# A change to a kernel

A Trainium2 kernel in raw Bass. Each change is traced through the code before it is run; then its result is given, and at the end why.

## The inputs

From the reference program:

~~~python
D_MODEL = 1024
BATCH = 1
SEQ = 512
DEPTH = 2
HEAD_DIM = 64
BLOCK = 128
A_Q_HEADS = 8
A_KV_HEADS = 2
A_WINDOW = 128
B_Q_HEADS = 8
B_KV_HEADS = 2
CMP_LEN = 32
CMP_STRIDE = 16
CMP_HIDDEN = 128
SLC_LEN = 64
N_SLC = 16
N_LOCAL_SLC = 2
B_WINDOW = 512
D_FF = 2816
CONV_WIDTH = 3
ROPE_THETA = 10000.0
EPS = 1e-6
TINY = 1e-30
A_WIDTH = A_Q_HEADS * HEAD_DIM
A_KV_WIDTH = A_KV_HEADS * HEAD_DIM
B_WIDTH = B_Q_HEADS * HEAD_DIM
B_KV_WIDTH = B_KV_HEADS * HEAD_DIM
N_NSA_GATES = 3 * B_Q_HEADS
IN_SIZES = (A_WIDTH, A_KV_WIDTH, A_KV_WIDTH,
            B_WIDTH, B_KV_WIDTH, B_KV_WIDTH, B_KV_WIDTH, B_KV_WIDTH, B_KV_WIDTH, B_KV_WIDTH,
            N_NSA_GATES, D_MODEL, D_MODEL)
IN_COLS = sum(IN_SIZES)
N_A_LAYERS = DEPTH // 2
N_B_LAYERS = DEPTH - N_A_LAYERS
DN_HEADS = 8
DN_HEAD_DIM = D_MODEL // DN_HEADS
DN_WIDTH = DN_HEADS * DN_HEAD_DIM
CONV_K = 4
DN_CHUNK = 64
DA_HEADS = 8
DA_HEAD_DIM = D_MODEL // (2 * DA_HEADS)
DA_V_DIM = 2 * DA_HEAD_DIM
Q_BLOCK = 128
def setup_inputs(seed=0):
    out = dict(first_inputs(seed))
    for name, value in second_inputs(seed + 1).items():
        if name != "x":
            out[name + "_2"] = value
    return out
def setup_inputs(seed=0):
    import zlib
    import numpy as np
    out = dict(_drawn_inputs(seed))
    spreads = {}
    factors = {'cmp_b1': 3.075,
     'ffn_conv_b': 3.242,
     'a_norm_w_2': 6.255,
     'b_lambda_2': 7.12,
     'b_subln_w_2': 6.424}
    for name, (base, spread) in spreads.items():
        noise = np.random.default_rng([zlib.crc32(name.encode()), seed]).standard_normal(out[name].shape)
        drawn = base * np.exp(spread * noise) if base else spread * noise
        out[name] = __import__('jax').numpy.asarray(drawn.astype(out[name].dtype))
    for name, factor in factors.items():
        out[name] = (out[name] * factor).astype(out[name].dtype)
    return out
~~~

## The kernel

This version passes the check below. Parts that the changes do not touch are left out, as marked.

~~~python
from contextlib import ExitStack, contextmanager
import math
import numpy as np
import concourse.bass as bass
from concourse import mybir
F32 = mybir.dt.float32
I32 = mybir.dt.int32
U32 = mybir.dt.uint32
F32R = mybir.dt.float32r
ALU = mybir.AluOpType
ACT = mybir.ActivationFunctionType
AX = mybir.AxisListType.X
P = 128
T = 512
NT = T // P
D = 1024
KD = D // P
LAYERS = 2
HD = 64
R = 8
HIGHS = 2
# ... lines 22 to 29 left out
SCALE = HD ** -0.5
# ... lines 31 to 34 left out
PAD = FIRST_SLOTS - LAYERS * sum(S_LAYER)
# ... lines 36 to 71 left out
        self.eng, self.settled, self.old, self.new = eng, settled, old, new
# ... lines 73 to 79 left out
    def step(self, mark=None, ch=None, inc=1):
        ch = ch or self.chief
        self.n[ch] = self.n.get(ch, 0) + inc
        if mark:
            self.new.marks[self.tag + mark] = {ch: (self.n[ch], [name for name, _ in self.loops])}
        return inc
# ... lines 86 to 88 left out
    def value(self, ch, n, loops, back=None):
# ... lines 90 to 105 left out
    def at(self, mark, of=None, back=None, first=False):
        counts = self.old.marks.get(self.tag + mark) or self.old.marks.get(mark)
        if counts is None:
            return 1
        ch = of or next(iter(counts))
        n, loops = counts[ch]
        return self.value(ch, n, [] if first else loops, back)
    def so_far(self, ch=None):
        ch = ch or self.chief
        return self.value(ch, self.n[ch], [name for name, _ in self.loops])
    def following(self, ch, plus=1):
# ... lines 117 to 135 left out
        for ch, n in self.n.items():
# ... lines 137 to 142 left out
def build(nc, ins, out, old, new):
    ctx = ExitStack()
    with ctx:
        def sb(name, shape, dt=F32):
            return ctx.enter_context(nc.sbuf_tensor(name, shape, dt))
        def semaphore(name):
            return ctx.enter_context(nc.semaphore(name))
        pe_done, act_done, dve_done, pool_done = (semaphore(n) for n in ("pe_done", "act_done", "dve_done", "pool_done"))
        slot_used = semaphore("slot_used")
        weights_cast, weights_split = semaphore("weights_cast"), semaphore("weights_split")
        settled = semaphore("settled")
        const_in, positions_in, gains_in, small_in, result_out = (
            semaphore(n) for n in ("const_in", "positions_in", "gains_in", "small_in", "result_out"))
        x_in = [semaphore(f"x_in{k}") for k in range(KD)]
        rows_gathered, rows_scattered, rows_written = (
            [semaphore(f"{n}{i}") for i in range(2)] for n in ("rows_gathered", "rows_scattered", "rows_written"))
        rows_back = [semaphore(f"rows_back{t}") for t in range(NT)]
        slot_in = [semaphore(f"slot_in{r}") for r in range(R)]
        expert_in = [[semaphore(f"expert_in{m}_{p}") for p in range(SLOTS_JOB)] for m in range(2)]
        (expert_used, expert_cast, expert_split, rows_turned, rows_high, rows_low, gate_silu, hidden_made,
         hidden_turned, hidden_high, hidden_low, output_out, gather_number, scatter_number) = (
            [semaphore(f"{n}{m}") for m in range(2)]
# ... lines 165 to 167 left out
        psum = ctx.enter_context(nc.psum_tensor("psum", [P, 8, 512], F32))
        const = sb("const", [P, CC_COLS])
        def cc(name):
            return const[:, CC[name][0]:CC[name][1]]
        ident, ones, perm = cc("ident"), cc("ones"), cc("perm")
# ... lines 173 to 188 left out
        ring_r = nc.alloc_sbuf_tensor_at("ring_rounded", [P, R * D], F32R, offset=nc.sbuf_base - 4 * R * D) \
            .rearrange("p (a c) -> p a c", a=R)
        x = sb("x", [P, KD, T])
        ARENA = 37464
        arena = sb("arena", [P, ARENA])
        arena_start = nc.sbuf_base - 4 * ARENA
        def rounded(name, part):
            tiles, cols = part.shape[1:]
            twin = nc.alloc_sbuf_tensor_at(name, [P, tiles * cols], F32R, offset=arena_start + 4 * part.offset)
            return twin.rearrange("p (a c) -> p a c", a=tiles)
        used = [0]
        def take(*dims):
# ... lines 201 to 204 left out
            part = arena[:, start:start + n]
            if len(dims) > 1:
                letters = "abcd"[:len(dims)]
                part = part.rearrange(f"p ({' '.join(letters)}) -> p {' '.join(letters)}",
# ... lines 209 to 216 left out
        sq = sigb
# ... lines 218 to 226 left out
        cosT, sinT, rs = take(T), take(T), take(T)
# ... lines 228 to 246 left out
        highs = rounded("highs", arena[:, ARENA - HIGHS * D:].rearrange("p (a c) -> p a c", a=HIGHS))
# ... lines 248 to 257 left out
        def two_highs(name, part):
            both_ = rounded(name, part.rearrange("p (a b) t -> p a (b t)", b=2))
            return [both_[:, i, :] for i in range(2)]
# ... lines 261 to 284 left out
        xh = rounded("x_part0", take(KD, T))
        xl = [rounded(f"x_low{k}", (take(T) if k < 4 else z_slot(k)).unsqueeze(1))[:, 0] for k in range(KD)]
        late = arena[:, late_start:late_start + 8 * T].rearrange("p (a t) -> p a t", t=T)
        kd_b, vb_b, X_b = ([take(T), late[:, 2 * n], late[:, 2 * n + 1]] for n in range(3))
        K_b, T1_b, tg_b = ([take(T) for _ in range(n)] for n in (3, 2, 2))
        lt_b, M_b = ([take(T), late[:, 6 + n]] for n in range(2))
        K0_b, dm_b, osq_b = (take(T) for _ in range(3))
# ... lines 292 to 295 left out
        zo_high = [rounded(f"zo_high{g}", q_of(g).unsqueeze(1))[:, 0] for g in range(DH)]
        zo_low = [rounded(f"zo_low{g}", z_of(g).unsqueeze(1))[:, 0] for g in range(DH)]
# ... lines 298 to 302 left out
        def z_done(h, i):
            return [n for n, k in Z_STEPS.get(h, [[]] * 12)[i] if k == KD - 1]
        def norm_bank(m):
            return 4 + m % 4 if m < 12 else (4, 5, 3, 2)[m - 12]
        assert used[0] <= ARENA - HIGHS * D
        used[0] = 0
        sq3 = take(KD, T)
        kda = take(KD, T)
        vda = take(NT, D)
        qda = take(KD, T)
        oda = take(KD, T)
        osq = take(KD, T)
        xlow3 = take(KD, T)
        pda = take(6, T)
        ptd = take(2, T)
        rs3 = take(T)
# ... lines 319 to 326 stand in the diff
        sq4 = ehigh[:, 0:4].rearrange("p a (b t) -> p (a b) t", t=T)
        htm = ehigh[:, 4:8]
        yt = ehigh[:, 8:12]
        y2 = ew[:, 0:8].rearrange("p (a b) c -> p a b c", b=2)
        rs4 = ew[:, 8, 0:T]
        lg = take(NT, 36)
        rt_all = take(6 * NT, 32)
        rt = [rt_all[:, NT * i:NT * i + NT] for i in range(6)]
        rc = take(24, NT)
# ... lines 336 to 351 left out
        ew_r, ehigh_r = ([rounded(f"{name}_r{p}", part[:, p:p + 1])[:, 0] for p in range(SLOTS_JOB)]
                         for name, part in (("ew", ew), ("ehigh", ehigh)))
        xT_high_r, xT_low_r, hT_high_r, hT_low_r = (rounded(n, v) for n, v in (
# ... lines 355 to 360 left out
        CHAIN = [(j, kind, qt, [k for k in (qt - 1, qt) if k >= 0] if kind == "A" else list(range(qt + 1)))
                 for j in range(4) for qt in range(NT) for kind in ("A", "cmp", "slc", "win")]
        NP = len(CHAIN)
        KEYS = {"A": 0, "slc": 1, "win": 2}
        def bank_of_tile(r):
            return r if r < 5 else (r - 5) % 4
        def bank_before(r):
            return r - 5 if r < 9 else r - 4
        LAST_PAIR_LAST = (0, 1, 2, 4, 5, 6, 3, 7)
# ... lines 370 to 382 stand in the diff
            _, kind, _, kts = CHAIN[p]
            return NC if kind == "cmp" else P * len(kts)
        @blk.sync
        def _(sp):
            seq = Sequence(sp, settled, old, new, "dma_const", "dma_pos", "dma_gains", "dma_x", "dma_out", "dma_small")
            apart = SM["gains"][1]
            sp.dma_start(small[:, 0:apart], ins["small"][0][:, 0:apart]).then_inc(gains_in, 16)
            for k in range(KD):
                sp.dma_start(x[:, k, :], ins["xT"][:, k, :]).then_inc(x_in[k], 16)
# ... lines 392 to 399 left out
            for r in range(4, R):
# ... lines 401 to 403 left out
            def used(turn, r):
                sp.wait_ge(slot_used, turn * R + (r + 1))
            def fill(i0, i1):
                with sp.Fori(i0, i1) as i:
                    for r in range(R):
                        used(i, r)
                        sp.dma_start(ring[:, r, :], wstream[bass.ds(i * R + r, 1)]
                                     .rearrange("o p n -> (o p) n")).then_inc(slot_in[r], 16)
            def fill_experts(m):
# ... lines 413 to 423 left out
                first = expert(0)
# ... lines 425 to 456 left out
        def _(pool):
            seq = Sequence(pool, settled, old, new, "pool", "dma_g0", "dma_g1", "dma_y0", "dma_y1")
            pool.sem_inc(pool_done, seq.step(inc=16))
# ... lines 460 to 512 left out
            def at(table):
                return bass.IndirectOffsetOnAxis(ap=table, axis=0)
            for m in ("m0", "m1"):
                pool.wait_ge(dve_done, seq.at(f"{m}.start"))
                pool.sem_inc(settled, 1)
# ... lines 518 to 524 left out
                pool.wait_ge(slot_used, seq.at(f"{m}.ex.begin.pe", of="slot"))
# ... lines 526 to 530 left out
                def number(dst, table, job, numbered):
                    pool.sem_inc(settled, 1)
                    pool.tensor_copy(dst.bitcast(I32), table[:, bass.ds(job, 1)].bitcast(I32)).then_inc(numbered, 1)
                    pool.wait_ge(numbered, job + 1)
                    pool.sem_inc(settled, 1)
# ... lines 536 to 565 left out
        def _(pe):
            seq = Sequence(pe, settled, old, new, "pe", "slot", "split_pe")
            pe.sem_inc(pe_done, seq.step(inc=64))
            pe.sem_inc(slot_used, seq.step(ch="slot", inc=R))
# ... lines 570 to 575 left out
            def slot():
# ... lines 577 to 579 left out
            def weights():
                c = seq.n["slot"]
                pe.wait_ge(weights_split, seq.following("split_pe"))
                seq.step(ch="split_pe")
                return highs[:, c % HIGHS, :], ring_r[:, c % R, :]
            def product(acc, lhs, rhs, start, stop):
                pe.matmul(acc, lhs[0], rhs[0], start=start, stop=False)
                pe.matmul(acc, lhs[0], rhs[1], start=False, stop=False)
                return pe.matmul(acc, lhs[1], rhs[0], start=False, stop=stop)
            def tile(stage, r, src, drained=act_done, first=None):
                if r >= 4:
                    pe.wait_ge(drained, seq.at(f"{stage}.d{r - 4}"))
                w = [v.rearrange("p (k c) -> p k c", c=P) for v in weights()]
                for k in range(KD):
                    if r == 0 and first:
                        pe.wait_ge(dve_done, seq.at(f"{first}.lo{k}"))
                    mm = product(psum[:, r % 4, :], [v[:, k, :] for v in w],
                                 [v[:, k, :] for v in src], k == 0, k == KD - 1)
                mm.then_inc(slot_used, seq.step(f"{stage}.t{r}", ch="slot"))
# ... lines 599 to 638 left out
            def idle_products(n, bank):
                for _ in range(n):
                    pe.matmul(psum[:, bank, :], ones, const[:, 0:512], start=True, stop=True)
# ... lines 642 to 676 left out
            for l in range(LAYERS):
              with seq.layer(l):
# ... lines 679 to 744 left out
                def turn(p):
                    _, kind, qt, kts = CHAIN[p]
# ... lines 747 to 757 left out
                def weigh(p):
                    j, kind, qt, kts = CHAIN[p]
                    cols_out = slice(0, P) if kind == "A" else slice(P, 2 * P)
                    first, last = kind in ("A", "cmp"), kind in ("A", "win")
# ... lines 762 to 1147 left out
            pe.sem_inc(settled, 1)
# ... lines 1149 to 1152 left out
            def scores2(u):
                hd_, qt = u // 4, u % 4
                if qt == 0:
                    pe.wait_ge(act_done, seq.at(f"qk.d{2 * hd_ + 1}"))
                if u >= 2:
                    pe.wait_ge(act_done, seq.at(f"a{u - 2}.e"))
                for s_ in range(2):
                    dims = slice(HD * s_, HD * s_ + HD)
                    pe.matmul(psum[:, 2 * (u % 2) + s_, 0:(qt + 1) * P], qda[dims, hd_, qt * P:(qt + 1) * P],
                              kda[dims, hd_, 0:(qt + 1) * P], start=True, stop=True) \
                        .then_inc(pe_done, seq.step(f"a{u}.S"))
            for r in range(2 * FIRST_HEADS):
                if r == 2 * FIRST_HEADS - 1:
                    pe.wait_ge(act_done, seq.at("qk.d3"))
# ... lines 1167 to 1172 left out
                w = [v.rearrange("p (k c) -> p k c", c=P) for v in weights()]
                for k in range(KD):
                    mm = product(psum[:, bank_of[r], :], [v[:, k, :] for v in w], [v[:, k, :] for v in x_parts],
                                 k == 0, k == KD - 1)
                mm.then_inc(slot_used, seq.step(f"qk.t{r}", ch="slot"))
            fill_weights = []
            def fill_step(i):
                n, k = i // KD, i % KD
                if k == 0:
                    pe.wait_ge(act_done, seq.at(f"qk.d{2 * FIRST_HEADS + n - 2}"))
                    fill_weights[:] = [v.rearrange("p (k c) -> p k c", c=P) for v in weights()]
                mm = product(psum[:, (5, 7)[n % 2], :], [v[:, k, :] for v in fill_weights],
                             [v[:, k, :] for v in x_parts], k == 0, k == KD - 1)
                if k == KD - 1:
                    mm.then_inc(slot_used, seq.step(f"qk.t{2 * FIRST_HEADS + n}", ch="slot"))
            def turn2(u):
                pe.wait_ge(dve_done, seq.at(f"a{u}.p"))
                if u:
                    pe.wait_ge(act_done, seq.at(f"a{u - 1}.t"))
                for i in range(u % 4 + 1):
                    mm = pe.transpose(psum[:, 4, i * P:(i + 1) * P], pda[:, 2 * (u % 3), i * P:(i + 1) * P], ident)
                mm.then_inc(pe_done, seq.step(f"a{u}.T"))
            def weigh2(u):
# ... lines 1196 to 1211 stand in the diff
                    scores2(u + 2)
                steps = list(range(done, done + FILL[u]))
# ... lines 1214 to 1232 stand in the diff
        def _(act):
            seq = Sequence(act, settled, old, new, "act", "dma_h0", "dma_h1", "dma_b0", "dma_b1", "dma_b2", "dma_b3", "cast", "stream_act")
            seq.step(ch="stream_act", inc=R)
            act.sem_inc(act_done, seq.step(inc=64))
            for mi in range(2):
                act.sem_inc(output_out[mi], 1)
            def meet(stage):
                seq.note(f"{stage}.begin.act")
                act.wait_ge(act_done, seq.so_far())
                act.wait_ge(pe_done, seq.at(f"{stage}.begin.pe"))
                act.wait_ge(slot_used, seq.at(f"{stage}.begin.pe", of="slot"))
                act.wait_ge(dve_done, seq.at(f"{stage}.begin.dve"))
            def cast_weights(passed_over=0):
                r, value = seq.arrival("stream_act")
                act.wait_ge(slot_in[r], value)
                act.wait_ge(slot_used, seq.following("stream_act", -1 - passed_over))
                act.activation(highs[:, r % HIGHS, :], ring[:, r, :], ACT.Copy) \
                    .then_inc(weights_cast, seq.step(ch="cast"))
                seq.step(ch="stream_act")
            def high(stage, k, dst, src):
                act.wait_ge(dve_done, seq.at(f"{stage}.h{k}"))
                act.activation(dst[:, k, :], src[:, k, :], ACT.Copy) \
                    .then_inc(act_done, seq.step(f"{stage}.hi{k}"))
            def highs_of(stage, dst, src):
                for k in range(KD):
                    act.activation(dst[:, k, :], src[:, k, :], ACT.Copy) \
                        .then_inc(act_done, seq.step(f"{stage}.hi{k}"))
            def logs_and_exponentials():
                act.preload_act_table_set("natural_log_exp_and_others")
            def first_weights(high):
                for dst in high:
                    r, value = seq.arrival("stream_act")
                    act.wait_ge(slot_in[r], value)
                    act.activation(dst, ring[:, r, :], ACT.Copy) \
                        .then_inc(weights_cast, seq.step(ch="cast"))
                    seq.step(ch="stream_act")
            def highs_and_squares(stage, arrived, gain):
                for k in range(KD):
                    arrived(k)
                    act.activation(oab8_r[:, k, :], x[:, k, :], ACT.Copy, scale=gain[:, k:k + 1]) \
                        .then_inc(act_done, seq.step(f"{stage}.hi{k}"))
                    act.activation(sq[:, k, :], x[:, k, :], ACT.Square).then_inc(act_done, seq.step(f"{stage}.sq{k}"))
            def rstd(stage, div=D, eps="eps", bank=7):
                act.wait_ge(pe_done, seq.at(f"{stage}.ss"))
                act.activation(rs, psum[:, bank, :], ACT.Ln, bias=cc(eps), scale=1.0 / div) \
                    .then_inc(act_done, seq.step(f"{stage}.ln"))
                act.wait_ge(act_done, seq.so_far())
                act.activation(rs, rs, ACT.Exp, scale=-0.5).then_inc(act_done, seq.step(f"{stage}.rs"))
# ... lines 1281 to 1283 left out
            for l in range(LAYERS):
              with seq.layer(l):
# ... lines 1286 to 1301 left out
                for r in range(2, NFM):
# ... lines 1303 to 1308 left out
                    if r == 3:
                        act.wait_ge(pe_done, seq.at("n1.cols"))
                        act.activation(token_rs, psum[:, 7, 0:NT], ACT.Copy).then_inc(act_done, seq.step())
# ... lines 1312 to 1319 left out
                for kv in range(2):
                    act.wait_ge(slot_used, seq.at(f"cmp.u{kv}"))
                    act.activation(hid[:, kv, :], psum[:, 1 + kv, 0:2 * NC], ACT.Gelu_apprx_tanh,
                                        bias=sm("b1")[:, kv:kv + 1]).then_inc(act_done, seq.step(f"cmp.hid{kv}"))
# ... lines 1324 to 1332 left out
                def exps(p):
                    j, kind, _, _ = CHAIN[p]
# ... lines 1335 to 1337 left out
                    for g in range(2):
# ... lines 1339 to 1342 left out
                        act.activation(pbuf[:, u, 0:width(p)], psum[:, u, 0:width(p)], ACT.Exp, bias=c[:, 1, :],
                                       scale=SCALE, accum_out=c[:, 2, :]).then_inc(act_done, seq.step(f"h{p}.e"))
                def evict(p):
# ... lines 1346 to 1353 left out
                    act.activation(dst, src, ACT.Copy).then_inc(act_done, seq.step(f"h{p}.t"))
                def heads_out(q):
                    j, _, qt, _ = CHAIN[4 * q + 3]
# ... lines 1357 to 1362 left out
                act.wait_ge(slot_used, seq.at("tm.s3"))
                for t in (3, 0, 1, 2):
                    act.activation(values[:, :, t, :], psum[:, 4 + t, 0:3 * P].rearrange("p (b c) -> p b c", b=3), ACT.Copy,
                                   scale=token_rs[:, t:t + 1]).then_inc(act_done, seq.step())
                    act.activation(gate[:, t, :], psum[:, 4 + t, GATE_C:TM_COLS], ACT.Exp, scale=minus_token_rs[:, t:t + 1]) \
                        .then_inc(act_done, seq.step(f"tm.e{t}"))
                for p in range(0, NP, 2):
# ... lines 1370 to 1377 left out
                    if p % 4 == 2:
                        n = p // 4
                        act.wait_ge(slot_used, seq.at(f"gates.t{n}"))
# ... lines 1381 to 1385 left out
                for k in LAST_PAIR_LAST:
# ... lines 1387 to 1391 left out
                    act.activation(oab8_r[:, k, :], outs[:, k // 4, k % 4, :], ACT.Copy) \
                        .then_inc(act_done, seq.step(f"oab.hi{k}"))
# ... lines 1394 to 1405 left out
                for r in range(8):
                    act.wait_ge(slot_used, seq.at(f"out.t{r}"))
                    act.activation(oab8[:, r, :], psum[:, r % 4, :], ACT.Square) \
                        .then_inc(act_done, seq.step(f"n2.sq{r}"))
                    if r == 0:
                        logs_and_exponentials()
                    act.activation(y[:, r, :], psum[:, r % 4, :], ACT.Copy).then_inc(act_done, seq.step(f"out.d{r}"))
# ... lines 1413 to 1420 left out
                cast_weights(4)
# ... lines 1422 to 1427 left out
                def high_g(k):
                    act.wait_ge(dve_done, seq.at(f"up.f{k}"))
                    act.activation(g_high(k), g_ff[:, k, :], ACT.Copy) \
                        .then_inc(act_done, seq.step(f"down.hi{k}"))
                for r in range(2, 2 * PAIRS):
                    if r == 3 or r >= 5:
                        cast_weights()
# ... lines 1435 to 1439 left out
                act.wait_ge(slot_used, seq.at(f"up.t{2 * PAIRS - 1}"))
                for k in range(PAIRS):
                    if k + HIGHS < PAIRS:
                        cast_weights()
                    for n in LATE_HIGHS[k]:
                        if n >= EARLY + 8:
                            act.wait_ge(slot_used, seq.at(f"down.t{n - EARLY - 8}"))
                        high_g(n)
                    if k == PAIRS - HIGHS - 2:
                        logs_and_exponentials()
                passed = PAD if l == LAYERS - 1 else 0
                seq.step(ch="stream_act", inc=passed)
                first_weights(next_high)
                if l + 1 < LAYERS:
                    cast_weights(4)
                for c in (7, 0, 1, 2, 3, 4, 5, 6):
                    if c == 6:
                        act.wait_ge(slot_used, seq.at(f"down.t{PAIRS - 1}"))
                    else:
# ... lines 1459 to 1468 stand in the diff
            def layer_norm(stage, which, sq_, rs_, banks=(7, 6)):
                for k in range(KD):
                    act.wait_ge(dve_done, seq.at(f"{stage}.c{k}"))
                    act.activation(sq_[:, k, :], x[:, k, :], ACT.Square) \
                        .then_inc(act_done, seq.step(f"{stage}.sq{k}"))
                act.wait_ge(pe_done, seq.at(f"{stage}.ss"))
                act.activation(rs_, psum[:, banks[1], :], ACT.Ln, bias=cc("lneps"), scale=1.0 / D) \
                    .then_inc(act_done, seq.step())
                act.wait_ge(act_done, seq.so_far())
                act.activation(rs_, rs_, ACT.Exp, scale=-0.5).then_inc(act_done, seq.step(f"{stage}.rs"))
                for k in range(KD):
                    if k == 4 and stage in ROUTED:
                        act.wait_ge(pe_done, seq.at(f"{ROUTED[stage]}.rc"))
                        act.activation(s2("ab")[:, 0:NT + 36], psum[:, 5, 0:NT + 36], ACT.Copy)                             .then_inc(act_done, seq.step(f"{stage}.rc"))
                    act.wait_ge(dve_done, seq.at(f"{stage}.n{k}"))
                    act.activation(x[:, k, :], x[:, k, :], ACT.Identity, bias=norm_rows[:, 2 * which + 1, k:k + 1],
                                   scale=norm_rows[:, 2 * which, k:k + 1]).then_inc(act_done, seq.step(f"{stage}.x{k}"))
# ... lines 1486 to 1489 left out
            for k in range(KD):
                act.wait_ge(dve_done, seq.at(f"L{LAYERS - 1}.n4.x{k}"))
                act.activation(xh[:, k, :], x[:, k, :], ACT.Copy).then_inc(act_done, seq.step(f"xdn.hi{k}"))
            def decay_terms():
# ... lines 1494 to 1499 left out
                act.activation(sc[:, 3, 0:8], s2("alog"), ACT.Exp).then_inc(act_done, seq.step())
                act.wait_ge(dve_done, seq.at("ab.abs"))
                act.activation(sc[:, 2, :], sc[:, 1, :], ACT.Exp, scale=-1.0).then_inc(act_done, seq.step())
                act.wait_ge(act_done, seq.so_far())
                act.activation(sc[:, 2, :], sc[:, 2, :], ACT.Ln, bias=cc("one")).then_inc(act_done, seq.step("ab.sp"))
            act.wait_ge(dve_done, seq.at("dn.zeros"))
            def dn_out(n):
                act.wait_ge(slot_used, seq.at(f"dn.t{n}"))
                if n >= 24:
                    act.activation(z_of(n - 24), psum[:, DN_BANK[n], :], ACT.Copy).then_inc(act_done, seq.step(f"dn.d{n}"))
# ... lines 1510 to 1524 left out
            def norm_square(m):
# ... lines 1526 to 1528 left out
                act.activation(norm_sq[m % 4], (q_of, k_of)[m % 2](m // 2), ACT.Square) \
                    .then_inc(act_done, seq.step(f"nq{m}.sq"))
            def norm_scale(which):
                logs_and_exponentials()
                for m in which:
                    act.wait_ge(pe_done, seq.at(f"nq{m}.ss"))
                    act.activation(norm_sq[m % 4], psum[:, norm_bank(m), :], ACT.Ln, bias=cc("eps")) \
                        .then_inc(act_done, seq.step(f"nq{m}.ln"))
                act.wait_ge(act_done, seq.so_far())
                for m in which:
                    act.activation(norm_sq[m % 4], norm_sq[m % 4], ACT.Exp, scale=-0.5) \
                        .then_inc(act_done, seq.step(f"nq{m}.rs"))
            for n in range(24):
# ... lines 1542 to 1548 left out
                if n >= 6 and n % 6 < 2:
                    first = 4 * (n // 6 - 1) + 2 * (n % 6)
                    norm_square(first)
                    norm_square(first + 1)
                if n == 6:
                    act.wait_ge(pe_done, seq.at("ab.gc"))
                    act.activation(bg[:, GC, :], psum[:, 5, 0:32], ACT.Copy).then_inc(act_done, seq.step("ab.gcc"))
                    act.activation(bg[:, EL, :], psum[:, 5, 32:64], ACT.Exp).then_inc(act_done, seq.step("ab.el"))
                    act.activation(sc[:, 4, :], psum[:, 5, 0:32], ACT.Exp).then_inc(act_done, seq.step("ab.egc"))
                    act.wait_ge(dve_done, seq.at("ab.dif"))
                    act.activation(bg[:, EKD, :], sc[:, 5, :], ACT.Exp).then_inc(act_done, seq.step("ab.ekd"))
            def row_exp(g):
# ... lines 1561 to 1563 left out
                act.activation(eg_b, psum[:, 6, :], ACT.Exp).then_inc(act_done, seq.step(f"d{g}.egb"))
            def decay(g):
                act.wait_ge(dve_done, seq.at(f"d{g}.masked"))
                act.activation(dm_b, dm_b, ACT.Exp).then_inc(act_done, seq.step(f"d{g}.dec"))
            def level_out(g, lev):
# ... lines 1569 to 1571 left out
                act.activation(T1_b[lev % 2], psum[:, 0, :], ACT.Copy).then_inc(act_done, seq.step(f"d{g}.Ts{lev}"))
            def new_values(g, t):
# ... lines 1574 to 1576 left out
                act.activation(vn_b, psum[:, 3, 0:P], ACT.Copy).then_inc(act_done, seq.step(f"d{g}.vn{t}"))
            def out_square(g):
                act.wait_ge(pe_done, seq.at(f"d{g}.o{NT - 1}"))
                act.activation(osq_b, psum[:, 4 + g % 2, :], ACT.Square).then_inc(act_done, seq.step(f"d{g}.osq"))
            def out_log(g):
# ... lines 1582 to 1584 left out
                act.activation(osq_b, psum[:, 1, :], ACT.Ln, bias=cc("eps"), scale=1.0 / P) \
                    .then_inc(act_done, seq.step(f"d{g}.ln"))
            def out_scale(g):
                act.wait_ge(act_done, seq.at(f"d{g}.ln"))
                act.activation(osq_b, osq_b, ACT.Exp, scale=-0.5).then_inc(act_done, seq.step(f"d{g}.ors"))
            def zo_hi(g):
                act.wait_ge(dve_done, seq.at(f"d{g}.z"))
                act.activation(zo_high[g], z_of(g), ACT.Copy).then_inc(act_done, seq.step(f"zo.hi{g}"))
# ... lines 1593 to 1645 left out
            def experts(m, which):
# ... lines 1647 to 1661 left out
                act.activation(rc[:, 9, :], rc[:, 8, :], ACT.Exp).then_inc(act_done, seq.step(f"{m}.e2"))
# ... lines 1663 to 1667 left out
                def cast(p, landed):
                    act.wait_ge(expert_in[mi][p], landed)
                    act.activation(ehigh_r[p], ew[:, p, :], ACT.Copy).then_inc(expert_cast[mi], 1)
                def rows_out(job):
                    act.wait_ge(rows_turned[mi], job + 1)
                    act.activation(xT_high_r.rearrange("p k c -> p (k c)"), psum[:, 0:2, :].rearrange("p b c -> p (b c)"),
                                   ACT.Copy).then_inc(rows_high[mi], 1)
# ... lines 1675 to 1720 left out
                layer_norm(m, which, sq4, rs4, (7, 1))
            experts("m0", 1)
            act.sem_inc(settled, 1)
            for half in range(2):
                for _ in range(4):
                    cast_weights()
                act.wait_ge(slot_used, seq.at(f"vda{half}.s3"))
                for t in range(NT):
                    act.activation(vda[:, t, 512 * half:512 * half + 512], psum[:, 4 * half + t, :], ACT.Copy) \
# ... lines 1730 to 1732 left out
            def qk_out(r):
                bank = bank_of[r] if r < 2 * FIRST_HEADS else (5, 7)[r % 2]
                dst, hd_ = QK_TILES[r]
                act.wait_ge(slot_used, seq.at(f"qk.t{r}"))
                act.activation(dst[:, hd_, :], psum[:, bank, :], ACT.Copy).then_inc(act_done, seq.step(f"qk.d{r}"))
                cast_weights()
# ... lines 1739 to 1741 left out
            act.wait_ge(dve_done, seq.at("lam.s"))
            act.activation(lam[:, 132:134], lam[:, 130:132], ACT.Exp).then_inc(act_done, seq.step("lam.e"))
            def exps2(u):
# ... lines 1745 to 1747 left out
                    act.wait_ge(pe_done, seq.at(f"a{u - 3}.T"))
                c = dcols[:, u % 4, :]
                for s_ in range(2):
                    act.activation(pda[:, 2 * (u % 3) + s_, 0:w], psum[:, 2 * (u % 2) + s_, 0:w], ACT.Exp,
                                   bias=c[:, 2 + s_:3 + s_], scale=SCALE, accum_out=c[:, 4 + s_:5 + s_]) \
                        .then_inc(act_done, seq.step(f"a{u}.e"))
            def head_out(hd_):
                act.wait_ge(pe_done, seq.at(f"a{4 * hd_ + 3}.o"))
# ... lines 1756 to 1766 stand in the diff
            for u in range(NU):
                if 1 < u + 1 < NU:
                    exps2(u + 1)
                w = (u % 4 + 1) * P
                act.wait_ge(pe_done, seq.at(f"a{u}.T"))
                if u >= 2:
                    act.wait_ge(pe_done, seq.at(f"a{u - 2}.o"))
# ... lines 1774 to 1793 stand in the diff
        def _(dve):
            seq = Sequence(dve, settled, old, new, "dve", "split", "stream_dve")
            seq.step(ch="stream_dve", inc=R)
            dve.sem_inc(dve_done, seq.step(inc=64))
            def split_weights(n, of=None):
                for i in range(n):
                    c = seq.n["stream_dve"]
                    high = highs[:, c % HIGHS, :] if of is None else of[i]
                    dve.wait_ge(weights_cast, seq.following("split"))
                    dve.tensor_tensor(ring_r[:, c % R, :], ring[:, c % R, :], high.bitcast(F32), ALU.subtract).then_inc(weights_split, seq.step(ch="split"))
                    seq.step(ch="stream_dve")
            def meet(stage):
# ... lines 1806 to 1808 left out
                dve.wait_ge(slot_used, seq.at(f"{stage}.begin.pe", of="slot"))
                dve.wait_ge(act_done, seq.at(f"{stage}.begin.act"))
            def low(stage, k, dst, src, hi):
                dve.wait_ge(act_done, seq.at(f"{stage}.hi{k}"))
                dve.tensor_tensor(dst[:, k, :], src[:, k, :], hi[:, k, :].bitcast(F32), ALU.subtract) \
                    .then_inc(dve_done, seq.step(f"{stage}.lo{k}"))
            def low_of(stage, k, gain):
                dve.wait_ge(act_done, seq.at(f"{stage}.hi{k}"))
                dve.scalar_tensor_tensor(h_r[:, k, :], x[:, k, :], gain[:, k:k + 1], oab8_r[:, k, :].bitcast(F32),
                                         ALU.mult, ALU.subtract).then_inc(dve_done, seq.step(f"{stage}.lo{k}"))
            def residual_and_lows(stage, dst, src, gain, low_k):
                dve.wait_ge(act_done, seq.at(f"{stage}.rs"))
                for k in range(KD + 2):
                    if k < KD:
                        dve.scalar_tensor_tensor(dst[:, k, :], src(k), gain[:, k:k + 1], rs, ALU.mult, ALU.mult) \
# ... lines 1824 to 1830 left out
            def sum_of_squares(stage, src, order=range(KD), which=None):
                for n, k in enumerate(order):
                    if which is not None and n not in which:
                        continue
                    dve.wait_ge(act_done, seq.at(f"{stage}.sq{k}"))
# ... lines 1836 to 1841 left out
            def add_up(acc, src, k, first=0):
                if k == first + 1:
                    dve.tensor_tensor(acc, src(first), src(k), ALU.add).then_inc(dve_done, seq.step())
# ... lines 1845 to 1847 left out
            def make_angles():
# ... lines 1849 to 1853 left out
                dve.tensor_scalar(ang, pf, cc("invf"), None, ALU.mult).then_inc(dve_done, seq.step())
# ... lines 1855 to 1859 left out
                dve.tensor_scalar(turns, turns, MAGIC, None, ALU.subtract).then_inc(dve_done, seq.step())
# ... lines 1861 to 1883 left out
            for l in range(LAYERS):
              with seq.layer(l):
# ... lines 1886 to 1914 left out
                dve.wait_ge(act_done, seq.at("n1.rs"))
                for r in range(NFM):
                    dve.wait_ge(slot_used, seq.at(f"fm.t{r}"))
# ... lines 1918 to 1935 left out
                def maxima(p):
                    j, kind, qt, _ = CHAIN[p]
# ... lines 1938 to 1962 left out
                def normalise(p):
                    j, kind, qt, _ = CHAIN[p]
# ... lines 1965 to 2048 left out
                for r in range(2 * PAIRS):
                    pair, half = r // 2, r % 2
# ... lines 2051 to 2077 left out
                passed = PAD if l == LAYERS - 1 else 0
# ... lines 2079 to 2129 left out
            def step(*args, mark=None, op=None):
                op(*args).then_inc(dve_done, seq.step(mark))
                dve.wait_ge(dve_done, seq.so_far())
# ... lines 2133 to 2316 left out
            def add_mix(stage, r, ps):
                dve.scalar_tensor_tensor(x[:, r, :], x[:, r, :], ALPHA, ps, ALU.mult, ALU.add) \
                    .then_inc(dve_done, seq.step(f"{stage}.r{r}"))
# ... lines 2320 to 2340 left out
            def experts(m):
# ... lines 2342 to 2445 left out
                def split(p, value):
                    dve.wait_ge(expert_cast[mi], value)
                    TT(ew_r[p], ew[:, p, :], ehigh_r[p].bitcast(F32), ALU.subtract).then_inc(expert_split[mi], 1)
                def rows_rest(job):
                    dve.wait_ge(rows_high[mi], job + 1)
                    TT(xT_low_r.rearrange("p k c -> p (k c)"), psum[:, 0:2, :].rearrange("p b c -> p (b c)"),
                       xT_high_r.rearrange("p k c -> p (k c)").bitcast(F32), ALU.subtract).then_inc(rows_low[mi], 1)
# ... lines 2453 to 2455 left out
                def hidden_rest(job):
                    dve.wait_ge(hidden_high[mi], job + 1)
                    TT(hT_low_r.rearrange("p f c -> p (f c)"), psum[:, 6, :],
                       hT_high_r.rearrange("p f c -> p (f c)").bitcast(F32), ALU.subtract).then_inc(hidden_low[mi], 1)
# ... lines 2460 to 2494 left out
                if m == "m0":
                    split_weights(2)
# ... lines 2497 to 2499 left out
            lp = s2("lam").rearrange("p (a b d) -> p a b d", a=2, b=2)
            step(lam[:, 0:128].rearrange("p (a d) -> p a d", a=2), lp[:, :, 0, :], lp[:, :, 1, :], ALU.mult,
                 op=dve.tensor_tensor)
            dve.tensor_reduce(lam[:, 130:132], lam[:, 0:128].rearrange("p (a d) -> p a d", a=2), AX, ALU.add) \
                .then_inc(dve_done, seq.step("lam.s"))
            split_weights(7 + 2 * FIRST_HEADS)
            dve.wait_ge(act_done, seq.at("lam.e"))
            step(lam[:, 134:135], lam[:, 133:134], lam[:, 132:133], ALU.subtract, op=dve.tensor_tensor)
            step(lam[:, 134:135], lam[:, 134:135], -LAM_INIT, None, ALU.add, op=dve.tensor_scalar)
            step(lam[:, 135:136], s2("subln"), 1.0 - LAM_INIT, None, ALU.mult, op=dve.tensor_scalar)
            def maxima2(u):
# ... lines 2511 to 2514 left out
                dve.tensor_tensor(banks[:, :, w - P:w], banks[:, :, w - P:w], rows(cc("causal"), 2), ALU.add) \
# ... lines 2516 to 2521 left out
            def combine(u):
                w = (u % 4 + 1) * P
                dve.wait_ge(act_done, seq.at(f"a{u}.e"))
                c = dcols[:, u % 4, :]
                p0, p1 = pda[:, 2 * (u % 3), 0:w], pda[:, 2 * (u % 3) + 1, 0:w]
                dve.reciprocal(c[:, 6:8], c[:, 4:6]).then_inc(dve_done, seq.step())
                dve.wait_ge(dve_done, seq.so_far())
                dve.tensor_tensor(c[:, 8:9], c[:, 7:8], lam[:, 134:135], ALU.mult) \
                    .then_inc(dve_done, seq.step())
                dve.tensor_scalar(p0, p0, c[:, 6:7], None, ALU.mult).then_inc(dve_done, seq.step())
# ... lines 2532 to 2537 stand in the diff
            for u in range(NU):
                if 1 < u + 1 < NU:
# ... lines 2540 to 2556 stand in the diff
                if r < KD - 1:
                    add_up(total3, lambda k: x[:, k, :], r)
                    seq.note("l1.acc")
            layer_norm("l1", rs3)
            experts("m1")
def constants():
    c = np.zeros((P, CC_COLS), np.float32)
    def put(name, a):
        c[:, CC[name][0]:CC[name][1]] = a
    i = np.arange(P)
    put("ident", np.eye(P))
    put("ones", np.ones((P, P)))
# ... lines 2569 to 2591 left out
    put("eps", EPS)
# ... lines 2593 to 2613 left out
def lay_out(a):
# ... lines 2615 to 2624 left out
        slots.append(by_token(np.concatenate([va, vsb, vwb, gn], axis=1)))
# ... lines 2626 to 2628 left out
        slots.append(np.concatenate([ba, bb], axis=2))
# ... lines 2630 to 2667 left out
    ln = np.stack([a[n][l] for l in range(LAYERS) for n in ("ln_mix_g_2", "ln_mix_b_2", "ln_ffn_g_2", "ln_ffn_b_2")])
# ... lines 2669 to 2691 left out
    for _ in range(3):
# ... lines 2693 to 2702 left out
~~~

## The check

Each version is built for the chip and then run in the instruction-level simulator with its race detector on. The run must end, and the outputs must be finite and agree with the reference within bounds. A version can fail by a data race, a semaphore race, a deadlock, NaN or inf, wrong values, a read of memory that it has not written, or a refusal by the build. The simulator fills memory that was never written with NaN and refuses most reads of bytes that still belong to an earlier tile.

## Change 1, to the kernel above

~~~diff
--- before.py
+++ after.py
@@ -319,8 +319,11 @@
         total3 = pda[:, 0]
         lam = take(160)
         dcols = take(4, 16)
-        sq3_r, oda_r, kda_r, xlow3_r = (rounded(n, v) for n, v in (
-            ("sq3_r", sq3), ("oda_r", oda), ("kda_r", kda), ("xlow3_r", xlow3)))
+        sq3_r, xlow3_r = (rounded(n, v) for n, v in (
+            ("sq3_r", sq3), ("xlow3_r", xlow3)))
+        kda_r, oda_r = ([rounded(f"{name}_r{k}", part[:, k:k + 1])[:, 0] for k in range(KD)]
+                        for name, part in (("kda", kda), ("oda", oda)))
+        wo2_high = two_highs("wo2_high", sq3[:, 0:4])
         used[0] = 0
         ew = take(SLOTS_JOB, D)
         ehigh = take(SLOTS_JOB, D)
@@ -370,13 +373,14 @@
         NU = 8 * NT
         FIRST_HEADS = 3
         QK_TILES = [(dst, hd) for hd in range(8) for dst in (kda, qda)]
-        FILL = [4 if u < 8 else 3 for u in range(24)] + [0] * 8
+        FILL = [4 if u % 5 == 0 and u < 25 else 3 if u < 25 else 0 for u in range(32)]
         FILL_DONE = {}
         for _u in range(NU):
             for _i in range(sum(FILL[:_u]), sum(FILL[:_u + 1])):
                 if _i % KD == KD - 1:
                     FILL_DONE.setdefault(_u, []).append(_i // KD)
-        SUMS = [(0, 0), (1, 1), (2, 5), (3, 7), (4, 2), (5, 3), (6, 4), (7, 6)]
+        WO2_BANK = [5, 7, 0, 1, 2, 3, 5, 4]
+        WO2_EARLY = {u: [(0, u - 25), (1, u - 25)] for u in range(25, 31)}
         TURNS = [(QA + j, fm[:, QA + j]) for j in range(4)] + [(KA, keys_r[:, 0])] \
             + [(QB + j, turned_q[:, j]) for j in range(4)] + [(KS, keys_r[:, 1]), (KW, keys_r[:, 2])]
         def width(p):
@@ -1196,16 +1200,29 @@
                 hd_, qt = u // 4, u % 4
                 pe.wait_ge(act_done, seq.at(f"a{u}.t"))
                 if qt == 0 and hd_:
-                    pe.wait_ge(act_done, seq.at(f"dan.in{hd_ - 1}"))
+                    pe.wait_ge(act_done, seq.at(f"dan.ln{hd_ - 1}"))
                 for i in range(qt + 1):
                     mm = pe.matmul(psum[:, 6, qt * P:(qt + 1) * P], vda[:, i, hd_ * P:(hd_ + 1) * P],
                                    ptd[:, u % 2, i * P:(i + 1) * P], start=(i == 0), stop=(i == qt))
                 mm.then_inc(pe_done, seq.step(f"a{u}.o"))
-            def sums_of(which):
-                for hd_, bank in which:
-                    pe.wait_ge(act_done, seq.at(f"dan.sq{hd_}"))
-                    pe.matmul(psum[:, bank, :], ones, osq[:, hd_, :], start=True, stop=True) \
-                        .then_inc(pe_done, seq.step(f"dan.ss{hd_}"))
+            def head_sum(hd_):
+                pe.wait_ge(act_done, seq.at(f"dan.in{hd_}"))
+                pe.matmul(psum[:, 6, :], ones, osq[:, hd_, :], start=True, stop=True) \
+                    .then_inc(pe_done, seq.step(f"dan.ss{hd_}"))
+            wo2_weights = []
+            def wo2_begin(high):
+                c = seq.n["slot"] + len(wo2_weights)
+                for i in range(2):
+                    seq.step(ch="split_pe")
+                pe.wait_ge(weights_split, seq.so_far("split_pe"))
+                for i in range(2):
+                    pair = (highs[:, (c + i) % HIGHS, :] if high is None else high[i], ring_r[:, (c + i) % R, :])
+                    wo2_weights.append([v.rearrange("p (k c) -> p k c", c=P) for v in pair])
+            def wo2_step(r, k):
+                pe.wait_ge(dve_done, seq.at(f"oo.lo{k}"))
+                pe.sem_inc(settled, 1)
+                return product(psum[:, WO2_BANK[r], :], [v[:, k, :] for v in wo2_weights[r]],
+                               [sq3_r[:, k, :], xlow3_r[:, k, :]], k == 0, k == KD - 1)
             done = 0
             for u in range(NU):
                 if u + 2 < NU:
@@ -1214,19 +1231,54 @@
                 done += FILL[u]
                 for i in steps[:-1]:
                     fill_step(i)
+                if u == 25:
+                    pe.wait_ge(act_done, seq.at("qk.d15"))
+                    wo2_begin(None)
+                early = WO2_EARLY.get(u, [])
+                for r, k in early[:1]:
+                    wo2_step(r, k)
+                if u == NU - 1:
+                    pe.wait_ge(act_done, seq.at(f"a{NU - 2}.e"))
+                    wo2_begin(wo2_high)
+                    wo2_step(2, 0)
+                    wo2_step(3, 0)
                 turn2(u)
+                for r, k in early[1:]:
+                    wo2_step(r, k)
+                if u % 4 == 1 and u > 4:
+                    head_sum(u // 4 - 1)
                 for i in steps[-1:]:
                     fill_step(i)
+                if u == NU - 1:
+                    wo2_step(2, 1)
+                    wo2_step(3, 1)
                 if u:
                     weigh2(u - 1)
-            sums_of(SUMS[:4])
+            for r in (2, 3):
+                wo2_step(r, 2)
             weigh2(NU - 1)
-            sums_of(SUMS[4:])
-            pe.wait_ge(act_done, seq.at("dan.rs0"))
-            idle_products(6, 4)
+            for k in (3, 4):
+                for r in (2, 3):
+                    wo2_step(r, k)
+            head_sum(7)
+            for r in (2, 3):
+                wo2_step(r, 5)
+            for k in (6, 7):
+                for r in range(4):
+                    mm = wo2_step(r, k)
+                    if k == KD - 1:
+                        mm.then_inc(slot_used, seq.step(f"wo2.t{r}", ch="slot"))
             pe.sem_inc(settled, 1)
-            for r in range(8):
-                tile("wo2", r, (kda_r, oda_r), drained=dve_done, first="oo")
+            for r in range(4, 8):
+                if r == 4:
+                    pe.wait_ge(act_done, seq.at(f"a{NU - 1}.e"))
+                if r == 6:
+                    pe.wait_ge(dve_done, seq.at("wo2.d0"))
+                w = [v.rearrange("p (k c) -> p k c", c=P) for v in weights()]
+                for k in range(KD):
+                    mm = product(psum[:, WO2_BANK[r], :], [v[:, k, :] for v in w],
+                                 [sq3_r[:, k, :], xlow3_r[:, k, :]], k == 0, k == KD - 1)
+                mm.then_inc(slot_used, seq.step(f"wo2.t{r}", ch="slot"))
             layer_norm_sums("l1", sq3, total3)
             experts("m1", x)
         @blk.scalar
@@ -1459,10 +1511,10 @@
                         act.wait_ge(pe_done, seq.at(f"down.c{c}"))
                     act.activation(sq[:, c, :], psum[:, c, :], ACT.Square) \
                         .then_inc(act_done, seq.step(f"n4.sq{c}"))
+                if l + 1 == LAYERS:
+                    cast_weights(4 + passed)
                 rstd("n4")
                 cast_weights(4 + passed)
-                if l + 1 == LAYERS:
-                    cast_weights(4 + passed)
             def da_high(k):
                 act.wait_ge(act_done, seq.at(f"m0.x{k}"))
                 act.activation(sq3_r[:, k, :], x[:, k, :], ACT.Copy).then_inc(act_done, seq.step(f"xda.hi{k}"))
@@ -1756,11 +1808,17 @@
                 act.activation(oda[:, hd_, :], psum[:, 6, :], ACT.Copy).then_inc(act_done, seq.step())
                 act.activation(osq[:, hd_, :], psum[:, 6, :], ACT.Square).then_inc(act_done, seq.step(f"dan.sq{hd_}"))
                 seq.note(f"dan.in{hd_}")
-            def logs_of(which):
-                for hd_, bank in which:
-                    act.wait_ge(pe_done, seq.at(f"dan.ss{hd_}"))
-                    act.activation(osq[:, hd_, :], psum[:, bank, :], ACT.Ln, bias=cc("eps"), scale=1.0 / P) \
-                        .then_inc(act_done, seq.step())
+            def head_log(hd_):
+                act.wait_ge(pe_done, seq.at(f"dan.ss{hd_}"))
+                act.activation(osq[:, hd_, :], psum[:, 6, :], ACT.Ln, bias=cc("eps"), scale=1.0 / P) \
+                    .then_inc(act_done, seq.step(f"dan.ln{hd_}"))
+            def head_exp(hd_):
+                act.wait_ge(act_done, seq.at(f"dan.ln{hd_}"))
+                act.activation(osq[:, hd_, :], osq[:, hd_, :], ACT.Exp, scale=-0.5) \
+                    .then_inc(act_done, seq.step(f"dan.rs{hd_}"))
+            def head_high(hd_):
+                act.wait_ge(dve_done, seq.at(f"dan.o{hd_}"))
+                act.activation(kda_r[hd_], oda[:, hd_, :], ACT.Copy).then_inc(act_done, seq.step(f"oo.hi{hd_}"))
             exps2(0)
             exps2(1)
             qk_out(2 * FIRST_HEADS - 1)
@@ -1774,20 +1832,25 @@
                 act.activation(ptd[:, u % 2, 0:w], psum[:, 4, 0:w], ACT.Copy).then_inc(act_done, seq.step(f"a{u}.t"))
                 if u and u % 4 == 0:
                     head_out(u // 4 - 1)
+                if u > 4 and u % 4 == 1:
+                    head_log(u // 4 - 1)
+                if u > 4 and u % 4 == 2:
+                    head_exp(u // 4 - 1)
+                if u > 8 and u % 4 == 0:
+                    head_high(u // 4 - 2)
                 for n in FILL_DONE.get(u, ()):
                     qk_out(2 * FIRST_HEADS + n)
-            logs_of(SUMS[:4])
+                if u == 25:
+                    first_weights(wo2_high)
             head_out(7)
-            logs_of(SUMS[4:])
-            act.wait_ge(act_done, seq.so_far())
-            for hd_ in range(8):
-                act.activation(osq[:, hd_, :], osq[:, hd_, :], ACT.Exp, scale=-0.5) \
-                    .then_inc(act_done, seq.step(f"dan.rs{hd_}"))
-            for k in range(KD):
-                act.wait_ge(dve_done, seq.at(f"dan.o{k}"))
-                act.activation(kda_r[:, k, :], oda[:, k, :], ACT.Copy).then_inc(act_done, seq.step(f"oo.hi{k}"))
-            for _ in range(8 - HIGHS):
-                cast_weights()
+            head_high(6)
+            head_log(7)
+            head_exp(7)
+            head_high(7)
+            cast_weights(2)
+            cast_weights(2)
+            cast_weights()
+            cast_weights()
             layer_norm("l1", 2, sq3, rs3)
             experts("m1", 3)
         @blk.vector
@@ -2532,6 +2595,14 @@
                 dve.wait_ge(dve_done, seq.so_far())
                 dve.scalar_tensor_tensor(p0, p1, c[:, 8:9], p0, ALU.mult, ALU.add) \
                     .then_inc(dve_done, seq.step(f"a{u}.p"))
+            def head_low(k):
+                dve.wait_ge(act_done, seq.at(f"oo.hi{k}"))
+                dve.tensor_tensor(oda_r[k], oda[:, k, :], kda_r[k].bitcast(F32), ALU.subtract) \
+                    .then_inc(dve_done, seq.step(f"oo.lo{k}"))
+            def head_scale(hd_):
+                dve.wait_ge(act_done, seq.at(f"dan.rs{hd_}"))
+                dve.scalar_tensor_tensor(oda[:, hd_, :], oda[:, hd_, :], lam[:, 135:136], osq[:, hd_, :],
+                                         ALU.mult, ALU.mult).then_inc(dve_done, seq.step(f"dan.o{hd_}"))
             maxima2(0)
             maxima2(1)
             split_weights(1)
@@ -2540,17 +2611,20 @@
                     maxima2(u + 1)
                 combine(u)
                 split_weights(len(FILL_DONE.get(u - 1, ())))
-            for hd_ in range(8):
-                dve.wait_ge(act_done, seq.at(f"dan.rs{hd_}"))
-                dve.scalar_tensor_tensor(oda[:, hd_, :], oda[:, hd_, :], lam[:, 135:136], osq[:, hd_, :],
-                                              ALU.mult, ALU.mult).then_inc(dve_done, seq.step(f"dan.o{hd_}"))
-            for k in range(KD):
-                low("oo", k, oda_r, oda, kda_r)
+                if u == 26:
+                    split_weights(2, of=wo2_high)
+                if u > 4 and u % 4 == 3:
+                    head_scale(u // 4 - 1)
+                if u > 8 and u % 4 == 1:
+                    head_low(u // 4 - 2)
+            head_low(6)
+            head_scale(7)
+            head_low(7)
             for r in range(8):
                 dve.wait_ge(slot_used, seq.at(f"wo2.t{r}"))
-                add_mix("l1", r, psum[:, r % 4, :])
+                add_mix("l1", r, psum[:, WO2_BANK[r], :])
                 seq.note(f"wo2.d{r}")
-                if r < 8 - HIGHS:
+                if r < 4:
                     split_weights(1)
                 if 0 < r < KD - 1:
                     dve.wait_ge(dve_done, seq.at(f"l1.r{r}"))
~~~

### Trace

1. Hunks in order.
   - SBUF views: `kda_r` and `oda_r` become lists of eight one-tile twins. `sq3_r` and `xlow3_r` stay whole. `wo2_high` is two views on `sq3[:, 0:4]`.
   - Constants: `FILL` is respread, `SUMS` goes, and `WO2_BANK` and `WO2_EARLY` arrive.
   - PE: `weigh2` waits `dan.ln`. `head_sum` uses bank 6. `wo2_begin` and `wo2_step` are new, with early wo2 steps inside the attention loop and a new tail for r = 4..7.
   - ACT, n4: one `cast_weights(4 + passed)` moves ahead of `rstd` in the last layer.
   - ACT, attention: `head_log`, `head_exp`, `head_high`, and `first_weights(wo2_high)` at u = 25.
   - DVE: `head_low`, `head_scale`, `split_weights(2, of=wo2_high)` at u = 26, and `add_mix` reads `WO2_BANK[r]`.

2. Views. `part[:, k:k+1]` has shape [P, 1, 512], which suits `rounded`. `two_highs` turns four tiles of 512 into two rows of 1024 columns, so `wo2_high[0]` lies on sq3 tiles 0 and 1, and `wo2_high[1]` on tiles 2 and 3. `rounded` uses `part.offset`, so these are the same bytes as `sq3_r[:, 0:4, :]`. No bytes are added.

3. Fill counts. Five consecutive turns give 4+3+3+3+3 = 16, and 25 turns give 80 = 10 tiles of 8 steps. Step 79 falls at u = 24, so `FILL_DONE[24]` is [9] and ACT runs `qk_out(15)` at u = 24. With 6 tiles before the loop, all 16 q/k tiles are covered. PE waits `qk.d15` at u = 25 before banks 5 and 7 take wo2 tiles 0 and 1, which covers the drains of both banks.

4. Bank 6 under the per-head sums. Is the head's output still there when the sum overwrites it? For head 5, ACT's `head_out(5)` at u = 24 waits `a23.o`, then notes `dan.in5`. PE's `head_sum(5)` at u = 25 waits `dan.in5`. ACT's `head_log(5)` at u = 25 waits `dan.ss5` and reads bank 6, and PE's `weigh2(24)`, the next writer, waits `dan.ln5`. The chain closes without a cycle: PE issues turn2(25), head_sum(5), weigh2(24), while ACT needs `a25.T` and `a23.o` before its log.

5. Head pipeline. The exp is at ACT u = 26, the scale at DVE u = 27, the high at ACT u = 28 and the low at DVE u = 29. PE's early step for k = 5 is at u = 30 and waits `oo.lo5`. Head 7 runs after the loop: head_out, high(6), log, exp, high(7), against DVE low(6), scale(7), low(7). PE issues `head_sum(7)` before its k = 6 and 7 steps, so no deadlock appears. `head_high(5)` overwrites `kda[:, 5]` at u = 28, and head 5's last scores are those of u = 23, already consumed.

6. Other banks. Tiles 2 and 3 take banks 0 and 1 at u = 31 after `a30.e`, while turn 31 scores in banks 2 and 3. Tiles 4 and 5 take banks 2 and 3 after `a31.e`. Tile 6 takes bank 5 after `wo2.d0`. Tile 7 takes bank 4, whose last reader is the copy marked `a31.t`, waited in `weigh2(31)`. These close.

7. Weight counts. There are 8 wo2 tiles: 2 casts precede them, 2 come from `first_weights`, and 4 casts follow. On DVE, the splits are 1 before the loop, 10 in it, 2 at u = 26 and 4 in the final loop. Before the change, the final loop did 6. The totals agree. The moved cast before `rstd` keeps the number of casts and its `slot_used` wait.

8. Who writes the moving operand of wo2? `head_high` writes `kda_r[hd_]` and `head_low` writes `oda_r[k]`. `wo2_step` passes `[sq3_r[:, k, :], xlow3_r[:, k, :]]`, and the tail loop for r = 4..7 does the same. Before the change the call was `tile("wo2", r, (kda_r, oda_r), ...)`. `sq3_r` holds the high part of x from `da_high` (`xda.hi`), and `xlow3` starts well past `kda` and `oda` in the arena. In the printed lines no PE instruction reads the new lists. The output projection therefore multiplies the attention's input, not its normalised output. The wait on `oo.lo{k}` guards bytes that the product does not read.

9. Does that misdirected read also meet a writer? ACT at u = 25 ends with `first_weights(wo2_high)`, writing sq3 tiles 0 and 1, then 2 and 3. Its waits before that are those of `exps2(26)`, `a25.T`, `a23.o`, `dan.ss5` and `slot_in`.
   - At u = 25 PE issues `wo2_step(0, 0)` before turn2(25), and `wo2_step(1, 0)` before `head_sum(5)`. Both reads of tile 0 precede `dan.ss5`. The Trainium skill, on TensorE, states that matmuls complete in program order, so `dan.ss5` proves these two reads finished. They are ordered before the write.
   - At u = 26 PE issues `wo2_step(0, 1)`, reading `sq3_r[:, 1, :]`. It comes after `dan.ss5`'s increment, so ACT does not wait for it.

10. Does PE wait for ACT's write before that u = 26 read? `weigh2(24)` waits `a24.t` and `dan.ln5`, both ahead of `first_weights` in ACT's order. `scores2(28)` waits `qk.d15` and `a26.e`; `exps2(26)` is issued at the start of ACT's u = 25, also ahead. `oo.lo1` dates from u = 13. `pe.sem_inc(settled, 1)` waits for nothing. turn2(26) waits `a26.p` and `a25.t`, again from before the write, and DVE's wait on the new casts stands after `combine(26)`. Neither `wo2_step(0, 1)` nor `wo2_step(1, 1)` is ordered with ACT's write of sq3 tile 1.

11. Later reads. At u = 27 `scores2(29)` waits `a27.e`, issued in ACT's u = 26 after both casts. Reads of tiles 2 and 3 are therefore ordered but return wo2 weight columns. Tiles 4 to 7 still hold x. All of these are finite written bytes, so neither NaN nor an unwritten read follows.

12. Weighing. Two faults share one cause. The missing order between ACT's cast into sq3 tile 1 and PE's reads at u = 26 holds on every schedule as a lack of any wait, and a race detector meets it during the run. The wrong projection input would show only in the final comparison. The forecast is a data race first, with wrong values behind it if the race went unreported.

Verdict before the run: it fails with a data race (chance of passing: 2 in 100).

### Result

The version read memory that it had not written, or went out of bounds.

~~~text
RuntimeError: Attempt to read data for sbuf tensor kda_r0_87 (id: 50) accessed memory that's potentially conflicting with
  - arena (line 147, 
~~~

## Trying a fix

The message, cut after `arena (line 147, `, names a read of `kda_r0_87`, the twin of head 0's tile, whose bytes still belong to `arena`. Only `head_low(0)` reads `kda_r[0]`, at DVE u = 9. Its writer `head_high(0)` belongs at ACT u = 8, since 8 // 4 - 2 = 0, but the added `if u > 8 and u % 4 == 0:` starts at u = 12, head 1. Nothing marks `oo.hi0`, so `seq.at` gives 1, already met by the opening increment of 64. The repair can issue `head_high(0)` at u = 8, after `dan.o0` at DVE u = 7; moving the low instead would leave head 0 without a high part. The slip of step 8 is mended too: both wo2 products take `kda_r[k]` and `oda_r[k]`, which also removes the reads of `sq3_r` from steps 9 and 10.

~~~diff
--- before.py
+++ after.py
@@ -1223,5 +1223,5 @@
                 pe.sem_inc(settled, 1)
                 return product(psum[:, WO2_BANK[r], :], [v[:, k, :] for v in wo2_weights[r]],
-                               [sq3_r[:, k, :], xlow3_r[:, k, :]], k == 0, k == KD - 1)
+                               [kda_r[k], oda_r[k]], k == 0, k == KD - 1)
             done = 0
             for u in range(NU):
@@ -1278,5 +1278,5 @@
                 for k in range(KD):
                     mm = product(psum[:, WO2_BANK[r], :], [v[:, k, :] for v in w],
-                                 [sq3_r[:, k, :], xlow3_r[:, k, :]], k == 0, k == KD - 1)
+                                 [kda_r[k], oda_r[k]], k == 0, k == KD - 1)
                 mm.then_inc(slot_used, seq.step(f"wo2.t{r}", ch="slot"))
             layer_norm_sums("l1", sq3, total3)
@@ -1837,5 +1837,5 @@
                 if u > 4 and u % 4 == 2:
                     head_exp(u // 4 - 1)
-                if u > 8 and u % 4 == 0:
+                if u > 4 and u % 4 == 0:
                     head_high(u // 4 - 2)
                 for n in FILL_DONE.get(u, ()):
~~~

ACT now makes highs 0 to 5 at u = 8 to 28 and highs 6 and 7 after the loop, matching the eight lows. The wait on `oo.lo{k}` then guards the bytes that PE reads, and `sq3` is free for `wo2_high` once `qk.t15` is done. ACT at u = 8 waits for `dan.o0`, issued at DVE u = 7, with no cycle back. The remaining risk lies in left-out waits on marks and in the experts' buffers over the same arena. A pass is likely. Chance of passing: 85 in 100.

The patched version passed the check.

By the printed guards all eight heads now get a high and a low part, and the wo2 products read them. The version passed the simulator's check and was not run on a chip. It cures both slips; the only wait it adds is the one on `dan.o0` that comes with `head_high(0)`. None of the three hunks was run alone, so the pass does not prove each by itself. `head_high(0)` could also stand elsewhere, after `dan.o0` and ahead of `head_low(0)`.

## Why change 1 failed

Two rules decide the case. The first is the checker's, inferred from the message: most reads under one name are refused while their bytes still belong to another overlapping name. The second is in the printed `at`: a mark that nobody sets gives a wait for 1, which here orders nothing. Before the change, ACT's and DVE's loops both ran over `range(KD)`, so every low had its high. On a chip `head_low(0)` would subtract keys instead of the high part. No printed product of the failing version reads that result, but the output would be wrong anyway, because `wo2_step` multiplies `sq3_r`.

The trace in hindsight. Step 5 is where the fault was missed. What it says of heads 5 and 7 holds, but it took them to stand for the others and never looked at head 0. Listing the guards at u = 8 and u = 9 would have shown the unpaired low. Step 8's "`head_high` writes `kda_r[hd_]`" is true of the function, but the step did not ask for which heads it is called. Step 11's "neither NaN nor an unwritten read follows" looked only at the `sq3` bytes, and even there it is unsafe: its own reads of tiles 2 and 3 go through `sq3_r` after ACT wrote those bytes as `wo2_high`, which the same name rule would likely refuse had the run got that far. Step 12 ranked a race at u = 26 first, although the faulty read comes at u = 9.

Step 8's wrong operand is real, and the patched version lacks it. The missing order of steps 9 and 10 also follows from the printed lines; whether the detector would report it was not run. It too is gone from the patched version, because the wo2 products no longer read `sq3_r`.

To carry over. When a pass over all heads is spread over a pipelined loop with shifted guards, list the indices each guard yields on each engine, the first included, and pair every consumer with its producer. Where an unset mark resolves to a wait for 1 that an opening increment has already met, the missing producer does not show as a hang.
